# A change to a kernel

A Trainium2 kernel in Tile for eight cores. Each change is traced through the code before it is run; then its result is given, and at the end why.

## The inputs

From the reference program:

~~~python
D_MODEL = 1024
BATCH = 1
SEQ = 256
DEPTH = 2
HG_HEADS = 4
HG_DK = 128
HG_DV = 128
HG_WIDTH = HG_HEADS * HG_DV
HG_CHUNK = 64
DA_HEADS = 4
DA_HEAD_DIM = 64
DA_V_DIM = 2 * DA_HEAD_DIM
DA_WIDTH = DA_HEADS * DA_V_DIM
Q_BLOCK = 128
D_FF = 2816
N_EXPERTS = 8
TOP_K = 2
D_FF_EXPERT = 3584
N_DENSE = (DEPTH + 1) // 2
N_MOE = DEPTH // 2
ADA_CHUNKS = 6
EPS = 1e-6
IN_SIZES = (HG_HEADS * HG_DK, HG_HEADS * HG_DK, HG_WIDTH, HG_WIDTH,
            DA_HEADS * 2 * DA_HEAD_DIM, DA_HEADS * 2 * DA_HEAD_DIM, DA_WIDTH,
            D_MODEL, D_MODEL)
D_IN = sum(IN_SIZES)
kernel_name = "hybrid_hgrn2_diffattn_moe_adaln"
_drawn_inputs = setup_float32
def setup_float32(seed: int = 0) -> dict:
    key = jax.random.key(0)
    ks = jax.random.split(key, 24)
    f32 = jnp.float32
    D = D_MODEL
    def nrm(k, shape, scale):
        return jax.random.normal(k, shape, f32) * scale
    def gain(k, shape):
        return 1.0 + 0.05 * jax.random.normal(k, shape, f32)
    return {
        "x": nrm(ks[0], (BATCH, SEQ, D), 1.0),
        "c": nrm(ks[1], (BATCH, D), 1.0),
        "ada_w": nrm(ks[2], (DEPTH, D, ADA_CHUNKS * D), 0.5 * D ** -0.5),
        "ada_b": nrm(ks[3], (DEPTH, ADA_CHUNKS * D), 0.02),
        "norm_mix_g": gain(ks[4], (DEPTH, D)),
        "norm_ffn_g": gain(ks[5], (DEPTH, D)),
        "w_in": nrm(ks[6], (DEPTH, D, D_IN), D ** -0.5),
        "hgrn_lb_logits": nrm(ks[7], (DEPTH, HG_HEADS * HG_DK), 0.5),
        "hgrn_norm_g": gain(ks[8], (DEPTH, HG_DV)),
        "da_qnorm_g": gain(ks[9], (DEPTH, DA_HEAD_DIM)),
        "da_knorm_g": gain(ks[10], (DEPTH, DA_HEAD_DIM)),
        "da_lambda": nrm(ks[11], (DEPTH, 4, DA_HEAD_DIM), 0.1),
        "da_subln_g": gain(ks[12], (DEPTH, DA_V_DIM)),
        "w_branch_a": nrm(ks[13], (DEPTH, HG_WIDTH, D), HG_WIDTH ** -0.5),
        "w_branch_b": nrm(ks[14], (DEPTH, DA_WIDTH, D), DA_WIDTH ** -0.5),
        "w_out": nrm(ks[15], (DEPTH, D, D), D ** -0.5),
        "ffn_w1": nrm(ks[16], (N_DENSE, D, D_FF), D ** -0.5),
        "ffn_w3": nrm(ks[17], (N_DENSE, D, D_FF), D ** -0.5),
        "ffn_w2": nrm(ks[18], (N_DENSE, D_FF, D), D_FF ** -0.5),
        "moe_router": nrm(ks[19], (N_MOE, D, N_EXPERTS), D ** -0.5),
        "moe_w1": nrm(ks[20], (N_MOE, N_EXPERTS, D, D_FF_EXPERT), D ** -0.5),
        "moe_w3": nrm(ks[21], (N_MOE, N_EXPERTS, D, D_FF_EXPERT), D ** -0.5),
        "moe_w2": nrm(ks[22], (N_MOE, N_EXPERTS, D_FF_EXPERT, D), D_FF_EXPERT ** -0.5),
    }
def setup_float32(seed=0):
    import zlib
    import numpy as np
    out = dict(_drawn_inputs(seed))
    spreads = {}
    factors = {'hgrn_norm_g': 4.492,
     'da_qnorm_g': 5.262,
     'da_knorm_g': 4.406,
     'da_lambda': 2.669,
     'da_subln_g': 4.607}
    for name, (base, spread) in spreads.items():
        noise = np.random.default_rng([zlib.crc32(name.encode()), seed]).standard_normal(out[name].shape)
        drawn = base * np.exp(spread * noise) if base else spread * noise
        out[name] = __import__('jax').numpy.asarray(drawn.astype(out[name].dtype))
    for name, factor in factors.items():
        out[name] = (out[name] * factor).astype(out[name].dtype)
    return out
def setup_inputs():
    return {k: jnp.asarray(v).astype(jnp.bfloat16) for k, v in setup_float32(0).items()}
~~~

## The kernel

This version passes the check below. Parts that the changes do not touch are left out, as marked.

~~~python
import math
import numpy as np
import ml_dtypes
import concourse.bass as bass
from concourse import mybir
G8 = [list(range(8))]
BF = mybir.dt.bfloat16
FH = mybir.dt.float16
F32 = mybir.dt.float32
I32 = mybir.dt.int32
A = mybir.ActivationFunctionType
O = mybir.AluOpType
X = mybir.AxisListType.X
CORES = ("core_a", "core_b", "hbm")
EPS = 1e-6
NEG = -1e30
LV = [256, 128, 64, 32, 16, 8, 4, 2]
RING = 15
SET_LN = "natural_log_exp_and_others"
SET_SILU = "silu_and_others"
def input_shard_spec():
    return {
# ... lines 23 to 34 left out
        "moe_w2": (None, CORES, None, None),
    }
def _tables():
    b = np.zeros((128, 708), np.float32)
    b[:, 0:128] = np.eye(128)
    b[0:64, 128:192] = 1.0
    b[64:128, 192:256] = 1.0
    b[:, 256:384] = np.triu(np.ones((128, 128)), 1)
    b[:, 384:512] = np.arange(1, 129)[None, :]
    s = np.arange(128)[:, None] % 32
    t = np.arange(32)[None, :]
    for i, B in enumerate([32, 16, 8, 4, 2]):
        h = B // 2
        b[:, 512 + 32 * i:544 + 32 * i] = (s // B == t // B) & (s % B < h) & (t % B >= h)
    b[:, 672:704] = s == t
    b[:, 704:708] = np.arange(128)[:, None] // 32 == np.arange(4)[None, :]
    per = np.zeros((8, 128, 8 + 384), np.float32)
    for r in range(8):
        per[r, :, r] = 1.0
        slope = 2.0 ** (-8.0 * (r % 4 + 1) / 4)
        q = np.arange(128)[:, None]
        k = np.arange(256)[None, :]
        d0 = q - k[:, :128]
        d1 = q + 128 - k
        per[r, :, 8:136] = np.where(d0 >= 0, -slope * d0, NEG)
        per[r, :, 136:392] = np.where(d1 >= 0, -slope * d1, NEG)
    return b.astype(ml_dtypes.bfloat16), per.astype(ml_dtypes.bfloat16)
def kernel(tc, ins, outs):
    nc = tc.nc
    V, S, P, T = nc.vector, nc.scalar, nc.gpsimd, nc.tensor
    out = outs[0]
    pid = nc.partition_id()
    cb, cper = _tables()
    tb_b = nc.inline_tensor(cb, name="tabb")
    tb_p = nc.inline_tensor(cper, name="tabp")
    with tc.sbuf_pool(name="cst", bufs=1) as cst, \
            tc.sbuf_pool(name="wk", bufs=1) as wk, \
# ... lines 72 to 74 left out
        def psum(dt=F32):
            return pp.tile([128, 512 if dt == F32 else 1024], dt, name="psb", tag="psb")
        warm_tile = ppw.tile([128, 512], F32, name="warm")
        keep = tc.keep_in_program_order
        def warm(n, marker=None, prev=None):
            for i in range(n):
                m = keep(T.matmul(warm_tile[:], zeros[:, 0:128], zeros[:, 0:512], start=True, stop=True))
                if i == 0 and prev is not None:
                    order_only(m, prev)
                if i == 0 and marker is not None:
                    after(m, marker)
        def after(inst, marker):
            if marker is not None:
                tc.add_manual_dep(inst.ins, marker.ins.name, mybir.DependencyInfo(mybir.DependencyClass.Sync, mybir.DependencyReason.DATA),
                                  reason="weight stream pacing")
        acts, pend = [], []
        def order_only(inst, prev):
            tc.add_manual_dep(inst.ins, prev.ins.name, mybir.DependencyInfo(mybir.DependencyClass.NoSync, mybir.DependencyReason.SCHED_ONLY),
                              reason="activation table order")
        def act(*a, **kw):
            inst = S.activation(*a, **kw)
            for p in pend:
                order_only(inst, p)
            acts.append(inst)
            if len(acts) > 3:
                pend.clear()
            return inst
        def table(name):
            inst = S.preload_act_table_set(name)
            for p in acts[-10:]:
                order_only(inst, p)
            acts.clear()
            pend[:] = [inst]
# ... lines 108 to 110 left out
        def done(*keys):
            consumed.update(keys)
        def ring(key):
            if key not in ring_tiles:
                order.append(key)
                ring_tiles[key] = rg.tile([128, 4096], BF, name="ring", tag="ring")
            return ring_tiles[key]
        def kp(ap):
            return ap.rearrange("(k p) c -> p k c", p=128)
        def view(key, n, c, off=0):
            return ring(key)[:, off:off + n * c].rearrange("p (k c) -> p k c", c=c)
        pieces = []
        def piece(key, off, n, c, src, parts=128):
            pieces.append((key, off, n, c, src, parts))
        def add_ada(l):
            src = kp(ins["ada_w"][l])
            for h in range(0, 8, 2):
                piece(f"ada{l}{h // 4}", 768 * (h % 4), 2, 768, src[:, h:h + 2])
        def add_win(l):
            src = kp(ins["w_in"][l])
            base = (pid % 4) * 128 + (pid // 4) * 2048
            step = 8 - 4 * l
            for j in (1, 0, 2, 3):
                for h in range(0, 8, step):
                    piece(f"wA{l}", 1024 * j + 128 * h, step, 128, src[:, h:h + step, bass.ds(base + 512 * j, 128)])
            for j in range(2):
                for h in range(0, 8, step):
                    piece(f"wB{l}", 1024 * j + 128 * h, step, 128, src[:, h:h + step, bass.ds(pid * 128 + 3584 + 1024 * j, 128)])
        def add_out(l):
            piece(f"wB{l}", 2048, 4, 128, kp(ins["w_branch_a"][l]))
            piece(f"wB{l}", 2560, 4, 128, kp(ins["w_branch_b"][l]))
            piece(f"wB{l}", 3072, 8, 128, ins["w_out"][l].rearrange("(p k) c -> p k c", k=8))
        def add_gu(c):
            for nm, w in (("g", "moe_w1"), ("u", "moe_w3")):
                n = 1 if c < 3 else 2
                for h in range(0, 8, n):
                    piece(f"{nm}{c}", 512 * h, n, 512, kp(ins[w][0, 0])[:, h:h + n, 512 * c:512 * c + 512])
# ... lines 148 to 154 left out
        for h in range(2):
            piece("f2", 1024 * h, 1, 1024, ins["ffn_w2"][0, 128 * h:128 * h + 128].unsqueeze(1))
        piece("f2", 2048, 1, 1024, ins["ffn_w2"][0, 256:352].unsqueeze(1), 96)
        add_win(1)
        add_out(1)
# ... lines 160 to 167 left out
        ptr = [0]
        def stream(us, marker=None):
            while ptr[0] < len(pieces):
                key, off, k, c, src, parts = pieces[ptr[0]]
                us -= k * max(c * 2, 512) * parts / 360e3
                if us < 0 or key not in ring_tiles and len(order) >= RING and order[len(order) - RING] not in consumed:
                    return
                ptr[0] += 1
                dst = view(key, k, c, off)
                if parts < 128:
                    dst = dst[0:parts]
                after(nc.sync.dma_start(out=dst, in_=src), marker)
        table(SET_LN)
        crow = cst.tile([8, 128], BF, name="crow")
        zeros = cst.tile([128, 512], BF, name="zeros")
        V.memset(zeros[:], 0.0)
        rows = cst.tile([128, 128], BF, name="rows")
        V.memset(rows[:], 0.0)
        cB = cst.tile([128, 708], BF, name="cB")
        cP = cst.tile([128, 392], BF, name="cP")
        nc.sync.dma_start(out=crow[:], in_=ins["c"][0].rearrange("(k p) -> k p", p=128))
        nc.scalar.dma_start(out=cB[:, 0:128], in_=tb_b[:, 0:128])
        stream(3.4)
        R_AB, R_NM, R_NF, R_HG, R_SL, R_LB, R_QN, R_KN, R_LV = 8, 20, 36, 52, 54, 56, 58, 60, 62
        nc.scalar.dma_start(out=rows[8:20, :], in_=ins["ada_b"].rearrange("l (j p) -> (l j) p", p=128))
        nc.scalar.dma_start(out=rows[20:36, :], in_=ins["norm_mix_g"].rearrange("l (j p) -> (l j) p", p=128))
        nc.scalar.dma_start(out=rows[36:52, :], in_=ins["norm_ffn_g"].rearrange("l (j p) -> (l j) p", p=128))
        xes = tc.sbuf_pool(name="entry", bufs=1)
        xe = xes.__enter__()
        xt = xe.tile([128, 2, 1024], BF, name="xt")
        nc.sync.dma_start(out=xt[:], in_=ins["x"][0].rearrange("(t p) d -> p t d", p=128))
        stream(1.1)
        nc.sync.dma_start(out=cB[:, 128:708], in_=tb_b[:, 128:708])
        nc.sync.dma_start(out=cP[:], in_=tb_p[bass.ds(pid, 1)].rearrange("o p c -> (o p) c"))
        rows2 = cst.tile([128, 128], BF, name="rows2")
        P.memset(rows2[:], 0.0)
        nc.gpsimd.dma_start(out=rows2[52:54, :], in_=ins["hgrn_norm_g"][:, :])
        nc.gpsimd.dma_start(out=rows2[54:56, :], in_=ins["da_subln_g"][:, :])
        nc.gpsimd.dma_start(out=rows2[56:58, :], in_=ins["hgrn_lb_logits"][:, :])
        for R_, nm in ((R_QN, "da_qnorm_g"), (R_KN, "da_knorm_g")):
            nc.gpsimd.dma_start(out=rows2[R_:R_ + 2, :].rearrange("l (h d) -> l h d", h=2),
                                in_=ins[nm][:, :].unsqueeze(1).broadcast_to([2, 2, 64]))
        nc.gpsimd.dma_start(out=rows2[62:70, 0:64], in_=ins["da_lambda"].rearrange("l a d -> (l a) d"))
        rt = cst.tile([128, 8], BF, name="rt")
        nc.gpsimd.dma_start(out=rt[:], in_=ins["moe_router"][0])
        stream(1.5)
        ident = cB[:, 0:128]
        bones = cB[:, 128:256]
        triu = cB[:, 256:384]
        iota1 = cB[:, 384:512]
        maskt = cB[:, 512:704].rearrange("p (l t) -> p l t", t=32)
        abias = cP[:, 8:392]
        onest = cst.tile([128, 128], BF, name="onest")
        P.memset(onest[:], 1.0)
        ones = onest[:]
        onesf = cst.tile([128, 256], F32, name="onesf")
        P.memset(onesf[:], 1.0)
        epst = cst.tile([128, 1], F32, name="epst")
        V.memset(epst[:], EPS)
        idh = cst.tile([128, 128], FH, name="idh")
        V.tensor_copy(idh[:], ident)
        cF = cst.tile([128, 128], F32, name="cF")
        P.tensor_copy(cF[:], ident)
        vec = cst.tile([128, 128], F32, name="vec")
        ps = psum(dt=BF)
        T.transpose(ps[:, 0:8], crow[:], ident[0:8, 0:8])
        tmp = cst.tile([128, 4, 8], F32, name="cst_tmp")
        V.tensor_copy(tmp[:, 3], ps[:, 0:8])
# ... lines 236 to 238 left out
        cs = cst.tile([128, 8], FH, name="cs")
        V.tensor_tensor(cs[:], tmp[:, 3], tmp[:, 2], O.mult)
        ps = psum(dt=BF)
        T.transpose(ps[:, 0:128], rows[:], ident)
        V.tensor_copy(vec[:, 8:52], ps[:, 8:52])
        onehot = cst.tile([128, 8], F32, name="onehot")
        agt = {}
        for n, sh, dt in (("ada0", [128, 8, 6], F32), ("ada1", [128, 8, 6], F32), ("o", [128, 8, 256], FH), ("y", [128, 8, 256], FH),
                          ("x", [128, 8, 154], F32), ("f", [128, 8, 256], BF)):
            agt[n] = wk.tile(sh, dt, name="ag_" + n)
# ... lines 249 to 255 left out
        with tc.collective(replica_groups=G8, shared_outs=[t[:] for t in agt.values()], sems=nsem) as cc:
            sem_i = [0]
            pace = [None]
            def gather(name, src, repeat="R p f -> S p R f", rearrange=None, sizes=None):
                sem = cc.sems[sem_i[0]]
                sem_i[0] += 1
                dst = agv[name]
                if rearrange:
                    inc = cc.remote_dma_broadcast_einops(dst, src, remote_sem=sem, rearrange=rearrange)
                else:
                    inc = cc.remote_dma_broadcast_einops(dst, src, remote_sem=sem, repeat=repeat, sizes=sizes)
                cc.wait_inc(sem, inc, acquire=[dst])
                return dst
            def ada_layer(l, hook=None):
                ps = psum()
                keep(T.matmul(ps[:, 0:6], zeros[:, 0:128], zeros[:, 0:6], start=True, stop=False))
                for k in range(8):
                    if l == 0 and k == 6:
                        warm(4)
                    for j in range(6):
                        keep(T.matmul(ps[:, j:j + 1], view(f"ada{l}{k // 4}", 4, 768)[:, k % 4, 128 * j:128 * j + 128],
                                      cs[:, k:k + 1], start=False, stop=k == 7 and j == 5))
                done(f"ada{l}0", f"ada{l}1")
                mine = wk.tile([128, 6], F32, name="ada_m", tag=f"ada_m{l}")
                pace[0] = V.tensor_tensor(mine[:], ps[:, 0:6], vec[:, R_AB + 6 * l:R_AB + 6 * l + 6], O.add)
                full = gather(f"ada{l}", mine[:])
                hook and hook(cc.last_trigger)
                fv = full.rearrange("p r j -> p (r j)").rearrange("p (c k) -> p c k", k=8)
                res = cst.tile([128, 2, 8], F32, name=f"adaA{l}")
                V.scalar_tensor_tensor(res[:, 0], fv[:, 1], 1.0, vec[:, R_NM + 8 * l:R_NM + 8 * l + 8], O.add, O.mult)
                V.scalar_tensor_tensor(res[:, 1], fv[:, 4], 1.0, vec[:, R_NF + 8 * l:R_NF + 8 * l + 8], O.add, O.mult)
                shb = cst.tile([128, 2, 8], FH, name=f"shb{l}")
                V.tensor_copy(shb[:], fv[:, 0:4:3])
                own_t = cst.tile([128, 5, 8], F32, name=f"ownt{l}")
                oh = onehot[:].unsqueeze(1).broadcast_to([128, 2, 8])
                own_ops = [V.tensor_tensor(own_t[:, 0:2], res[:], oh, O.mult),
                           V.tensor_tensor(own_t[:, 2:4], fv[:, 2:6:3], oh, O.mult),
                           V.tensor_tensor(own_t[:, 4], fv[:, 3], onehot[:], O.mult)]
                own = cst.tile([128, 5], F32, name=f"own{l}")
                V.tensor_reduce(own[:], own_t[:], X, O.add)
                return dict(fv=fv, a=res, shb=shb, own=own, own_ops=own_ops)
            def start_rest(trig):
                trig = pace[0]
                order_only(V.tensor_copy(onehot[:], cP[:, 0:8]), trig)
                stream(11.8, trig)
                stream(5.4, trig)
            AD0 = ada_layer(0, start_rest)
            AD = {0: AD0}
            ps = psum(dt=BF)
            keep(T.transpose(ps[:, 0:128], rows2[:], ident))
            vec2 = V.tensor_copy(vec[:, 52:128], ps[:, 52:128])
            xsq = xe.tile([128, 2, 1024], BF, name="xsq")
            st = xe.tile([128, 4], F32, name="st")
            act(xsq[:, 0], xt[:, 0], A.Square, accum_out=st[:, 0:1])
            m = V.scalar_tensor_tensor(xsq[:, 1], xt[:, 1], 1.0, xt[:, 1], O.mult, O.mult, accum_out=st[:, 1:2])
            order_only(vec2, m)
            lamp = cst.tile([128, 4], F32, name="lamp")
            lams = cst.tile([128, 4], F32, name="lams")
            nlam = cst.tile([128, 2], F32, name="nlam")
            lvv = vec[:, R_LV:R_LV + 8].rearrange("p (l b) -> p l b", b=2)
            V.tensor_tensor(lamp[:], lvv[:, :, 0], lvv[:, :, 1], O.mult)
            lampb = cst.tile([128, 2, 4], BF, name="lampb")
# ... lines 318 to 321 left out
            xn = xe.tile([128, 2, 1024], FH, name="xn")
            for t in range(2):
                m = V.tensor_scalar(xn[:, t], xt[:, t], st[:, 2 + t:3 + t], None, O.mult)
            hT = xe.tile([128, 8, 256], FH, name="hT")
# ... lines 326 to 328 left out
            def hcol(k):
                b = 2 if k == 4 else k // 4
                o0 = 0 if k == 4 else 256 * (k % 4)
                return pts[b][:, o0:o0 + 256]
# ... lines 333 to 337 left out
            for i in range(2):
                keep(T.matmul(ps[:, 0:4], ones, lampb[:, i], start=i == 0, stop=i == 1))
            for k in (0, 5, 1, 6, 2, 7, 3, 4):
                pv = hcol(k)
# ... lines 342 to 346 left out
            for l in range(2):
                order_only(V.tensor_tensor(nlam[:, l:l + 1], lams[:, 2 * l + 1:2 * l + 2], lams[:, 2 * l:2 * l + 1], O.subtract), last)
                V.tensor_scalar(nlam[:, l:l + 1], nlam[:, l:l + 1], -lam_init[l], None, O.add)
            for m in AD0["own_ops"]:
                order_only(m, last)
            gq = cst.tile([128, 2], F32, name="gq")
            gsl = cst.tile([128, 2], F32, name="gsl")
            lb = cst.tile([128, 4], F32, name="lb")
            lnp = cst.tile([128, 1], F32, name="lnp")
            def small_vectors():
                V.tensor_scalar(gq[:], vec[:, R_QN:R_QN + 2], 0.125, None, O.mult)
                for l in range(2):
                    V.tensor_scalar(gsl[:, l:l + 1], vec[:, R_SL + l:R_SL + l + 1], 1.0 - lam_init[l], None, O.mult)
                V.tensor_tensor(lb[:, 0:1], vec[:, R_LB:R_LB + 1], vec[:, R_LB + 1:R_LB + 2], O.subtract)
                act(lb[:, 1:2], lb[:, 0:1], A.Exp)
                V.tensor_scalar(lb[:, 1:2], lb[:, 1:2], 1.0, None, O.add)
                V.reciprocal(lb[:, 2:3], lb[:, 1:2])
                V.tensor_scalar(lb[:, 3:4], lb[:, 2:3], -1.0, 1.0, O.mult, O.add)
                V.tensor_scalar(lb[:, 2:3], lb[:, 2:3], 1e-30, None, O.add)
                act(lnp[:], lb[:, 3:4], A.Ln)
            xr = wk.tile([128, 256], F32, name="xr")
            def rstd_from(dst, src, n):
                act(dst, src, A.Ln, scale=1.0 / n, bias=epst[:])
                return act(dst, dst, A.Exp, scale=-0.5)
            def bcast_rstd(full, tag):
                tot = wk.tile([128, 2], F32, name="tot", tag="tot" + tag)
                V.tensor_reduce(tot[:], full[:, :, 0:2].rearrange("p r t -> p t r"), X, O.add)
                act(tot[:], tot[:], A.Ln, scale=1.0 / 1024, bias=epst[:])
                rep = wk.tile([128, 2, 128], FH, name="rep", tag="rep")
                act(rep[:], tot[:].unsqueeze(2).broadcast_to([128, 2, 128]), A.Exp, scale=-0.5)
                def finish():
                    ps = psum()
                    for t in range(2):
                        keep(T.matmul(ps[:, 128 * t:128 * t + 128], rep[:, t], idh[:], start=True, stop=True))
                    R = wk.tile([128, 256], F32, name="R", tag="R")
                    if tag == "f":
                        V.tensor_copy(R[:], ps[:, 0:256])
                    else:
                        act(R[:], ps[:, 0:256], A.Copy)
                    return R
                return finish
            def send_x(a_own, fill):
                pay = wk.tile([128, 130], F32, name="pay", tag="pay")
                V.tensor_scalar(pay[:].bitcast(FH)[:, 4:260], xr[:], a_own, None, O.mult)
                sq = wk.tile([128, 256], BF, name="sqx", tag="sqx")
                act(sq[:], xr[:], A.Square)
                ps = psum()
                for t in range(2):
                    T.matmul(ps[:, t:t + 1], sq[:, 128 * t:128 * t + 128], ones[:, 0:1], start=True, stop=True)
                warm(fill)
                pace[0] = V.tensor_copy(pay[:, 0:2], ps[:, 0:2])
                return gather("x", pay[:])
            def sigmoid(dst, x, prev):
                order_only(act(dst, x, A.Exp, scale=-1.0), prev)
                V.tensor_scalar(dst, dst, 1e18, 1.0, O.min, O.add)
                act(dst, dst, A.Ln)
                act(dst, dst, A.Exp, scale=-1.0)
            def proj_bias(l, sh):
                psb = psum()
                for j in range(6):
                    w_ = view(f"wA{l}", 8, 128, 1024 * j) if j < 4 else view(f"wB{l}", 8, 128, 1024 * (j - 4))
                    for k in range(8):
                        keep(T.matmul(psb[:, j:j + 1], w_[:, k], sh[:, k:k + 1], start=k == 0, stop=k == 7))
                bias = wk.tile([128, 6], F32, name="pbias")
                V.tensor_copy(bias[:], psb[:, 0:6])
                nbias = wk.tile([128, 6], F32, name="pnbias")
                V.tensor_scalar(nbias[:], bias[:], -1.0, None, O.mult)
                return bias, nbias
            def mixer(l, hsrc, R, bias_sh):
                z = wk.tile([128, 256], F32, name="z", tag="z")
                qkv = wk.tile([128, 3, 256], FH, name="qkv", tag="qkv")
                bias = None
                def wcol(j):
                    return view(f"wA{l}", 8, 128, 1024 * j) if j < 4 else view(f"wB{l}", 8, 128, 1024 * (j - 4))
# ... lines 421 to 424 left out
                def block_g():
                    gate_mm.append(psum())
                    block_mm(3, gate_mm[0])
                def block_mm(j, ps, off=0, mid=None):
                    for i, k in enumerate((0, 1, 5, 2, 6, 3, 7, 4)):
                        if mid is not None and i == 6:
                            mid()
                        keep(T.matmul(ps[:, off:off + 256], wcol(j)[:, k], hsrc[:, k, 0:256], start=i == 0, stop=i == 7))
# ... lines 433 to 435 left out
                R = Rbox[0] if Rbox else None
                if R is None:
                    za = wk.tile([128, 256], F32, name="za")
                    act(za[:], pz[:, 0:256], A.Abs)
                    mza = V.tensor_copy(z[:], pz[:, 0:256])
                else:
                    zr = wk.tile([128, 256], F32, name="zr")
# ... lines 443 to 448 left out
                for p_ in pa + [ps4]:
                    T.matmul(p_[:, 0:1], ident, ones[:, 0:1], start=True, stop=True)
                def z_bias(prev=None):
                    if R is None:
                        return prev
                    m = V.tensor_scalar(z[:], zr[:], bias[:, 1:2], None, O.add)
                    if prev is not None:
                        order_only(m, prev)
                    return m
                def z_abs(dst):
                    keep(act(dst, zr[:], A.Abs, bias=bias[:, 1:2]))
                def evac(wk, a, prev=None, dve=False):
# ... lines 461 to 463 left out
                    else:
                        t = wk.tile([128, 256], F32, name="evqv", tag=f"evqv{a}")
# ... lines 466 to 476 left out
                def branch_mm(j):
                    block_mm(j, ps4, 256 * (j - 4))
                def gate(wk, prev):
                    gs = wk.tile([128, 256], F32, name="gs_h")
# ... lines 481 to 483 left out
                    else:
                        gt = wk.tile([128, 256], F32, name="gt_h")
                        order_only(V.tensor_tensor(gt[:], pg[:, 0:256], R[:], O.mult), prev)
                        keep(act(gs[:], gt[:], A.Exp, scale=-1.0, bias=nbias[:, 3:4]))
                    prev = yield
                    order_only(V.tensor_scalar(gs[:], gs[:], 1e18, 1.0, O.min, O.add), prev)
                    keep(act(gs[:], gs[:], A.Ln))
                    prev = yield
# ... lines 492 to 494 left out
                    else:
                        m = V.scalar_tensor_tensor(gs[:], gt[:], bias[:, 3:4], gs[:], O.add, O.mult)
                    order_only(m, prev)
                    yield gs
                op = wk.tile([128, 256], FH, name="op", tag="op")
                with tc.If(pid < 4) as cmp:
                    with tc.sbuf_pool(name=f"hgp{l}", bufs=1, reuse_waits="tile") as ph:
                        hg_body(l, z, z_bias, (za[:], mza) if l == 0 else z_abs, qkv, evac, gate, block_g, branch_mm, op, pa, ph)
# ... lines 503 to 508 left out
                sg = wk.tile([128, 2, 256], F32, name="sg", tag="sg")
# ... lines 510 to 512 left out
                else:
                    m = V.tensor_tensor(sg[:], ps4[:].rearrange("p (a t) -> p a t", a=2), R[:].unsqueeze(1).broadcast_to([128, 2, 256]), O.mult)
                    yield m
                    for i in range(2):
# ... lines 517 to 530 left out
                ya = wk.tile([128, 2, 256], F32, name="ya", tag="ya")
                V.tensor_tensor(ya[:, 0], psA[:, 0:256], sg[:, 0], O.mult)
                V.tensor_tensor(ya[:, 1], psB[:, 0:256], sg[:, 1], O.mult)
                yb = wk.tile([128, 256], FH, name="yb", tag="yb")
# ... lines 535 to 545 left out
            def head_norm(wk, o, n, lhsT, gain, dst, ps, tag, prev=None):
                sq = wk.tile([128, 256], BF, name="hsq", tag="hsq" + tag)
                act(sq[:], o, A.Square)
                keep(T.matmul(ps[:, 0:256], lhsT, sq[:], start=True, stop=True))
                rs = wk.tile([128, 256], F32, name="hrs", tag="hrs" + tag)
                rstd_from(rs[:], ps[:, 0:256], n)
                V.scalar_tensor_tensor(dst, o, gain, rs[:], O.mult, O.mult)
                return ps
            def hg_body(l, zt, z_bias, z_abs, qkv, evac, gate, block_g, branch_mm, op, pa, wk):
# ... lines 555 to 558 left out
                a = wk.tile([128, 4, 256], F32, name="hga")
# ... lines 560 to 569 left out
                kd = wk.tile([128, 256], F32, name="hgkd")
                f = wk.tile([128, 256], F32, name="hgf")
                b2 = wk.tile([128, 2, 256], F32, name="hgb")
                if l == 0:
                    V.tensor_tensor_scan(b2[:, 1], onesf[:], ls, 0.0, O.mult, O.add)
                    keep(act(f[:], ls, A.Exp))
                    m = V.tensor_tensor(kd[:], ls, z, O.subtract)
                    evac(wk, 1, m)
                    keep(act(qkv[:, 0], kd[:], A.Exp))
                else:
# ... lines 580 to 584 left out
                    keep(act(qkv[:, 0], kd[:], A.Exp, bias=lnp[:]))
                    V.tensor_tensor_scan(b2[:, 1], onesf[:], ls, 0.0, O.mult, O.add)
                m = V.tensor_scalar(b2[:, 0], b2[:, 1], -1.0, None, O.mult)
                psv = pa[1][:].bitcast(FH)[:, 512:1024]
# ... lines 589 to 591 left out
                D = wk.tile([128, 7, 256], F32, name="hgD")
                F = wk.tile([128, 7, 256], FH, name="hgF")
                Wl = wk.tile([128, 8, 256], FH, name="hgW")
                def halves(tile, h, mid):
                    n = 128 // h
                    ps_ = tile.shape[1] * 256
                    if mid:
                        return bass.AP(tile[:].tensor, h - 1, [[ps_, 128], [2 * h, n], [256, 2], [0, h]])
                    return bass.AP(tile[:].tensor, 0, [[ps_, 128], [2 * h, n], [256 + h, 2], [1, h]])
                def lv(t, i, h):
                    return t[:, i].rearrange("p (n a b) -> p n a b", a=2, b=h)
# ... lines 603 to 606 left out
                STt = wk.tile([128, 384], FH, name="hgST")
# ... lines 608 to 615 left out
                vt = wk.tile([128, 2, 128], FH, name="vt_h")
# ... lines 617 to 648 left out
                Gm = wk.tile([128, 6, 2, 32], F32, name="hgG")
                V.tensor_tensor(Gm[:], Gv, maskt.unsqueeze(2).broadcast_to([128, 6, 2, 32]), O.mult)
                Gr = wk.tile([128, 2, 32], FH, name="hgGr")
                with nc.allow_low_precision(reason="the masks are disjoint: one term of each sum is not zero"):
                    mGr = V.tensor_reduce(Gr[:], Gm[:].rearrange("p l t c -> p t c l"), X, O.add)
                Sd = wk.tile([128, 2, 128], FH, name="hgSd")
                mSd = V.tensor_tensor(Sd[:].rearrange("p t (j c) -> p t j c", c=32), Gr[:].unsqueeze(2).broadcast_to([128, 2, 4, 32]),
                                cB[:, 704:708].unsqueeze(1).unsqueeze(3).broadcast_to([128, 2, 4, 32]), O.mult)
                gg.send(mGr)
                gs = gg.send(mSd)
                pso = pa[1]
# ... lines 660 to 663 left out
                sq = wk.tile([128, 256], BF, name="hsqh")
                keep(act(sq[:], pso[:, 0:256], A.Square))
                og = wk.tile([128, 256], F32, name="og_h")
                V.scalar_tensor_tensor(og[:], pso[:, 0:256], vec[:, R_HG + l:R_HG + l + 1], gs[:], O.mult, O.mult)
                ps = psS
                T.matmul(ps[:, 0:256], ones, sq[:], start=True, stop=True)
                rs = wk.tile([128, 256], F32, name="hrsh")
                rstd_from(rs[:], ps[:, 0:256], 128)
                warm(4)
                V.tensor_tensor(op[:], og[:], rs[:], O.mult)
            def da_body(l, zt, z_bias, qkv, evac, branch_mm, op, pa, wk):
                z_bias()
                qn = wk.tile([128, 256], FH, name="qn")
                kn = wk.tile([128, 256], FH, name="kn")
                psk = head_norm(wk, zt[:], 64, bones, vec[:, R_KN + l:R_KN + l + 1], kn[:], pa[0], "k")
                qlast = evac(wk, 0, dve=True)
                psq = head_norm(wk, qkv[:, 1], 64, bones, gq[:, l:l + 1], qn[:], pa[1], "q")
                pav = psum()
                psv = pav[:].bitcast(FH)
# ... lines 683 to 686 left out
                vt = wk.tile([128, 2, 128], FH, name="vt_d")
                m = V.tensor_copy(vt[:], psv[:, 0:256].rearrange("p (t c) -> p t c", t=2))
                mx = wk.tile([128, 4], F32, name="mx")
                lsum = wk.tile([128, 4], F32, name="lsum")
                pe = wk.tile([128, 2, 384], F32, name="pexp")
                for ps in (psk, psq):
                    keep(T.matmul(ps[:, 0:384], ident, abias, start=True, stop=False))
                for c in range(2):
                    pr = slice(64 * c, 64 * c + 64)
# ... lines 696 to 705 left out
                rl = wk.tile([128, 4], F32, name="rl")
                V.reciprocal(rl[:], lsum[:])
                V.scalar_tensor_tensor(rl[:, 2:4], rl[:, 2:4], nlam[:, l:l + 1], lsum[:, 0:2], O.mult, O.mult)
                dg = wk.tile([128, 2, 128], FH, name="dg")
                w = wk.tile([128, 384], FH, name="wda")
# ... lines 711 to 717 left out
                wT = wk.tile([128, 384], FH, name="wT")
# ... lines 719 to 722 left out
                sq = wk.tile([128, 256], BF, name="hsqo")
                act(sq[:], pso[:, 0:256], A.Square)
                ps = psq
                T.matmul(ps[:, 0:256], ones, sq[:], start=True, stop=True)
                og = wk.tile([128, 256], F32, name="og_d")
                V.tensor_scalar(og[:], pso[:, 0:256], gsl[:, l:l + 1], None, O.mult)
                rs = wk.tile([128, 256], F32, name="hrso")
# ... lines 730 to 732 left out
            mx0 = mixer(0, hT, None, None)
            stream(3.4, next(mx0))
            cw = [128, 128, 96]
            def fw(i):
                return view(("f1", "f3")[i], 8, 352)
            ps = psum(dt=BF)
            for t in range(2):
                keep(T.transpose(ps[:, 128 * t:128 * t + 128], xt[:, t, bass.ds(pid * 128, 128)], ident))
            xr_ps = ps
            V.tensor_copy(agt["x"][:].bitcast(FH)[:, :, 260:261], AD0["shb"][:, 1].unsqueeze(2))
            warm(3)
            ytrig = next(mx0)
            stream(3.5, ytrig)
            AD[1] = AD1 = ada_layer(1)
            order_only(V.tensor_copy(xr[:], xr_ps[:, 0:256]), pace[0])
            warm(4)
            next(mx0)
            xes.__exit__(None, None, None)
            xa32 = send_x(AD0["own"][:, 1:2], 4)
            stream(12.0, pace[0])
            xa = agt["x"][:].bitcast(FH)[:, :, 4:261]
            warm(2)
            Rf = bcast_rstd(xa32, "f")
            with tc.sbuf_pool(name="ffp", bufs=1, reuse_waits="tile") as wf:
                table(SET_SILU)
                fb = wf.tile([128, 6], F32, name="fb")
                hid = wf.tile([128, 3, 256], BF, name="hid")
                mk = None
                for j in range(3):
                    c = cw[j]
                    tt = wf.tile([128, 2, 256], F32, name="ftt", tag=f"ftt{j}")
# ... lines 764 to 775 left out
                fo = wf.tile([128, 8, 256], BF, name="fo")
# ... lines 777 to 787 left out
                fr = gather("f", fo[:], rearrange="R p S f -> S p R f")
                stream(3.4, fo_last)
                pb1 = proj_bias(1, AD1["shb"][:, 0])
                warm(4)
            ps = psum()
            for r in range(8):
                keep(T.matmul(ps[:, 0:256], ident, fr[:, r], start=r == 0, stop=r == 7))
            V.scalar_tensor_tensor(xr[:], ps[:, 0:256], AD0["own"][:, 3:4], xr[:], O.mult, O.add)
            xa32 = send_x(AD1["own"][:, 0:1], 7)
            stream(14.0, pace[0])
            mx1 = mixer(1, xa, lambda: bcast_rstd(xa32, "m"), pb1)
            stream(3.3, next(mx1))
            stream(3.7, next(mx1))
            next(mx1)
            pay = wk.tile([128, 154], F32, name="payr")
            xa2 = wk.tile([128, 256], FH, name="xa2")
            V.tensor_scalar(xa2[:], xr[:], AD1["own"][:, 1:2], None, O.mult)
            sq = wk.tile([128, 256], BF, name="sqx", tag="sqx")
            act(sq[:], xr[:], A.Square)
            shr = wk.tile([128, 128], FH, name="shr")
            V.tensor_copy(shr[:], AD1["own"][:, 4:5].broadcast_to([128, 128]))
            pst = psum(dt=FH)
            for t in range(2):
# ... lines 811 to 813 left out
            for t in range(2):
                T.matmul(psl[:, 9 * t:9 * t + 8], xa2[:, 128 * t:128 * t + 128], rt[:], start=True, stop=True)
                T.matmul(psl[:, 9 * t + 8:9 * t + 9], sq[:, 128 * t:128 * t + 128], ones[:, 0:1], start=True, stop=True)
            pxt = psum()
            for t in range(2):
# ... lines 819 to 823 left out
            xrT = wk.tile([128, 256], F32, name="xrT")
# ... lines 825 to 827 left out
            with tc.sbuf_pool(name="moe", bufs=1, reuse_waits="tile") as wm:
# ... lines 829 to 831 left out
                red = wm.tile([128, 27], F32, name="red")
                mred = V.tensor_reduce(red[:, 0:26], rf[:, :, 128:154].rearrange("p r c -> p c r"), X, O.add)
                rv = red[:, 0:18].rearrange("p (t c) -> p t c", c=9)
                rstd = wm.tile([128, 2], F32, name="mrstd")
                rstd_from(rstd[:], rv[:, :, 8], 1024)
                ow3 = wm.tile([128, 3, 8], F32, name="ow3")
                V.tensor_tensor(ow3[:], red[:].rearrange("p (a c) -> p a c", c=9)[:, :, 0:8], onehot[:].unsqueeze(1).broadcast_to([128, 3, 8]), O.mult)
                own3 = wm.tile([128, 3], F32, name="own3")
                V.tensor_reduce(own3[:], ow3[:], X, O.add)
                warm(4, mred)
                lg = wm.tile([128, 2, 8], F32, name="lg")
                for t in range(2):
                    V.scalar_tensor_tensor(lg[:, t], rv[:, t, 0:8], rstd[:, t:t + 1], red[:, 18:26], O.mult, O.add)
                m8 = wm.tile([128, 2, 8], F32, name="m8")
                for t in range(2):
                    V.max(m8[:, t], lg[:, t])
                rr = wm.tile([128, 2, 4], F32, name="rr")
                for t in range(2):
                    V.scalar_tensor_tensor(rr[:, t, 0:1], own3[:, t:t + 1], rstd[:, t:t + 1], own3[:, 2:3], O.mult, O.add)
                msk = wm.tile([128, 2], BF, name="msk")
# ... lines 852 to 859 left out
                pm = wm.tile([128, 4], F32, name="pm")
                V.scalar_tensor_tensor(pm[:, 0:2], psp[:, 0:2], 1.0, msk[:], O.add, O.mult)
                cnt = wm.tile([128, 3], I32, name="cnt")
                cov = wm.tile([128, 1], F32, name="cov")
                Psel = wm.tile([128, 2, 128], FH, name="Psel")
# ... lines 865 to 878 left out
                yov = wm.tile([128, 2, 1024], BF, name="yov")
                after(P.memset(yov[:], 0.0), mred)
                mzero = wm.tile([128, 512], BF, name="mzero")
                P.memset(mzero[:], 0.0)
                hE = wm.tile([128, 8, 128], BF, name="hE")
                def select(dst, P_, banks=None):
                    for h in range(2):
                        ps = banks[h] if banks else psum()
                        for k in range(4):
                            for t in range(2):
                                T.matmul(ps[:, 128 * k:128 * k + 128], rx[:, 4 * h + k, 128 * t:128 * t + 128], P_[:, t], start=t == 0, stop=t == 1)
                        if h == 0 and not banks:
                            for k in range(4):
                                act(dst[:, k], ps[:, 128 * k:128 * k + 128], A.Identity, bias=AD1["fv"][:, 3, k:k + 1])
                        else:
                            V.tensor_tensor(dst[:, 4 * h:4 * h + 4], ps[:].rearrange("p (k c) -> p k c", k=4),
                                            AD1["fv"][:, 3, 4 * h:4 * h + 4].unsqueeze(2).broadcast_to([128, 4, 128]), O.add)
# ... lines 896 to 901 left out
                def ptrans(off, bank=None):
                    Pc = wm.tile([128, 2, 128], BF, name="Pc", tag="Pc")
                    for t in range(2):
                        V.tensor_scalar(Pc[:, t], iota1, pm[:, off + t:off + t + 1], rr[:, t, 3:4], O.is_equal, O.mult)
                    psc = bank[:].bitcast(BF) if bank else psum(dt=BF)
                    for t in range(2):
                        T.transpose(psc[:, 128 * t:128 * t + 128], Pc[:, t], ident)
                    PT = wm.tile([128, 256], BF, name="PT", tag=f"PT{off}")
                    V.tensor_copy(PT[:], psc[:, 0:256])
                    return PT
                PT = ptrans(0)
                hm = wm.tile([128, 28, 128], BF, name="hm")
                for c in range(7):
                    wgu = (view(f"g{c}", 8, 512), view(f"u{c}", 8, 512))
                    for h in range(2):
# ... lines 917 to 924 left out
                        sl = wm.tile([128, 256], F32, name="msl", tag=f"msl{h}")
# ... lines 926 to 941 left out
                yT = wm.tile([128, 8, 128], BF, name="yT")
# ... lines 943 to 950 left out
                ysl = wm.tile([128, 1024], BF, name="ysl")
                ym = wm.tile([128, 2, 1024], BF, name="ym")
# ... lines 953 to 971 left out
                zb = wm.tile([128, 2, 128], BF, name="zb")
# ... lines 973 to 979 left out
def overflow(tc, nc, ins, wm, banks, pm, rstd, rr, iota1, select, ptrans, yov, g2c, cF):
    V, S, T = nc.vector, nc.scalar, nc.tensor
    with tc.sbuf_pool(name="ovf", bufs=1, reuse_waits="tile") as wo:
        P2 = wo.tile([128, 2, 128], FH, name="P2")
        for t in range(2):
            V.tensor_scalar(P2[:, t], iota1, pm[:, 2 + t:3 + t], rstd[:, t:t + 1], O.is_equal, O.mult)
        h2 = wo.tile([128, 8, 128], FH, name="h2")
# ... lines 987 to 989 left out
        zero = wo.tile([128, 512], BF, name="ozero")
# ... lines 991 to 993 left out
        with tc.For_i(0, 3584, 128) as f:
            wx = wo.tile([128, 2, 8, 128], BF, name="owx")
            for i, nm in enumerate(("moe_w1", "moe_w3")):
                nc.sync.dma_start(out=wx[:, i], in_=ins[nm][0, 0].rearrange("(k p) c -> p k c", p=128)[:, :, bass.ds(f, 128)])
            wd = wo.tile([128, 1024], BF, name="owd")
# ... lines 999 to 1002 left out
            sl = wo.tile([128, 128], F32, name="osl")
            S.activation(sl[:], ps[:, 0:128], A.Silu)
            hx = wo.tile([128, 128], BF, name="ohx")
# ... lines 1006 to 1010 left out
        ys = wo.tile([128, 1024], BF, name="oys")
        g2r = wo.tile([128, 8, 128], F32, name="og2r")
        V.tensor_copy(g2r[:], g2c.unsqueeze(2).broadcast_to([128, 8, 128]))
        for n in range(2):
# ... lines 1015 to 1017 left out
            g2s = wo.tile([128, 512], F32, name="og2s", tag=f"og2s{n}")
# ... lines 1019 to 1025 left out
~~~

## The check

Each version is built for the chip and then run in the instruction-level simulator with its race detector on. The run must end, and the outputs must be finite and agree with the reference within bounds. A version can fail by a data race, a semaphore race, a deadlock, NaN or inf, wrong values, a read of memory that it has not written, or a refusal by the build. The simulator fills memory that was never written with NaN and refuses most reads of bytes that still belong to an earlier tile. Tile gives a tile its slot at its first write; tiles of one tag take their slots in the order in which the code first writes them, while other ready work may be reordered; a deadlock over slots is found when the kernel is built. The race detector takes semaphore waits and drains, with what follows from them, as order. Queue order serves between TensorE's matmuls and transposes, except in the row-tile case below; on another engine it does not order a compute instruction's write after an earlier compute instruction's read, whatever the distance. It also counts as data races, when nothing orders them, two engines on one PSUM bank and 32-partition quadrant, reads included; two matmuls from different row tiles of one tiling mode into one bank and quadrant; and two Pool instructions in which different Q7 cores both read or both write the same 16 partitions, the cores being counted from each operand's start partition. A wait on an engine's compute instruction covers its earlier compute instructions. Most reads of SBUF or PSUM bytes last written under another tensor's name are refused, padding included.

## Change 1, to the kernel above

~~~diff
--- before.py
+++ after.py
@@ -35,29 +35,21 @@
         "moe_w2": (None, CORES, None, None),
     }
 def _tables():
-    b = np.zeros((128, 708), np.float32)
+    b = np.zeros((128, 324), np.float32)
     b[:, 0:128] = np.eye(128)
-    b[0:64, 128:192] = 1.0
-    b[64:128, 192:256] = 1.0
-    b[:, 256:384] = np.triu(np.ones((128, 128)), 1)
-    b[:, 384:512] = np.arange(1, 129)[None, :]
     s = np.arange(128)[:, None] % 32
     t = np.arange(32)[None, :]
     for i, B in enumerate([32, 16, 8, 4, 2]):
         h = B // 2
-        b[:, 512 + 32 * i:544 + 32 * i] = (s // B == t // B) & (s % B < h) & (t % B >= h)
-    b[:, 672:704] = s == t
-    b[:, 704:708] = np.arange(128)[:, None] // 32 == np.arange(4)[None, :]
-    per = np.zeros((8, 128, 8 + 384), np.float32)
+        b[:, 128 + 32 * i:160 + 32 * i] = (s // B == t // B) & (s % B < h) & (t % B >= h)
+    b[:, 288:320] = s == t
+    b[:, 320:324] = np.arange(128)[:, None] // 32 == np.arange(4)[None, :]
+    per = np.zeros((8, 128, 264), np.float32)
     for r in range(8):
-        per[r, :, r] = 1.0
+        per[r, :, 256 + r] = 1.0
         slope = 2.0 ** (-8.0 * (r % 4 + 1) / 4)
-        q = np.arange(128)[:, None]
-        k = np.arange(256)[None, :]
-        d0 = q - k[:, :128]
-        d1 = q + 128 - k
-        per[r, :, 8:136] = np.where(d0 >= 0, -slope * d0, NEG)
-        per[r, :, 136:392] = np.where(d1 >= 0, -slope * d1, NEG)
+        d = np.arange(128)[:, None] + 128 - np.arange(256)[None, :]
+        per[r, :, 0:256] = np.where(d >= 0, -slope * d, NEG)
     return b.astype(ml_dtypes.bfloat16), per.astype(ml_dtypes.bfloat16)
 def kernel(tc, ins, outs):
     nc = tc.nc
@@ -183,7 +175,7 @@
         V.memset(zeros[:], 0.0)
         rows = cst.tile([128, 128], BF, name="rows")
         V.memset(rows[:], 0.0)
-        cB = cst.tile([128, 708], BF, name="cB")
+        cB = cst.tile([128, 324], BF, name="cB")
         cP = cst.tile([128, 392], BF, name="cP")
         nc.sync.dma_start(out=crow[:], in_=ins["c"][0].rearrange("(k p) -> k p", p=128))
         nc.scalar.dma_start(out=cB[:, 0:128], in_=tb_b[:, 0:128])
@@ -197,8 +189,8 @@
         xt = xe.tile([128, 2, 1024], BF, name="xt")
         nc.sync.dma_start(out=xt[:], in_=ins["x"][0].rearrange("(t p) d -> p t d", p=128))
         stream(1.1)
-        nc.sync.dma_start(out=cB[:, 128:708], in_=tb_b[:, 128:708])
-        nc.sync.dma_start(out=cP[:], in_=tb_p[bass.ds(pid, 1)].rearrange("o p c -> (o p) c"))
+        nc.sync.dma_start(out=cB[:, 128:324], in_=tb_b[:, 128:324])
+        nc.sync.dma_start(out=cP[:, 128:392], in_=tb_p[bass.ds(pid, 1)].rearrange("o p c -> (o p) c"))
         rows2 = cst.tile([128, 128], BF, name="rows2")
         P.memset(rows2[:], 0.0)
         nc.gpsimd.dma_start(out=rows2[52:54, :], in_=ins["hgrn_norm_g"][:, :])
@@ -212,16 +204,25 @@
         nc.gpsimd.dma_start(out=rt[:], in_=ins["moe_router"][0])
         stream(1.5)
         ident = cB[:, 0:128]
-        bones = cB[:, 128:256]
-        triu = cB[:, 256:384]
-        iota1 = cB[:, 384:512]
-        maskt = cB[:, 512:704].rearrange("p (l t) -> p l t", t=32)
-        abias = cP[:, 8:392]
+        cC = cst.tile([128, 384], BF, name="cC")
+        bones, triu, iota1 = cC[:, 0:128], cC[:, 128:256], cC[:, 256:384]
+        maskt = cB[:, 128:320].rearrange("p (l t) -> p l t", t=32)
+        abias = cP[:, 0:384]
         onest = cst.tile([128, 128], BF, name="onest")
         P.memset(onest[:], 1.0)
         ones = onest[:]
         onesf = cst.tile([128, 256], F32, name="onesf")
         P.memset(onesf[:], 1.0)
+        P.memset(bones, 0.0)
+        for h in range(2):
+            P.memset(cC[64 * h:64 * h + 64, 64 * h:64 * h + 64], 1.0)
+        iotaf = xe.tile([128, 129], F32, name="iotaf")
+        V.tensor_tensor_scan(iotaf[:, 0:128], onesf[:, 0:128], onesf[:, 0:128], 0.0, O.mult, O.add)
+        V.tensor_copy(iota1, iotaf[:, 0:128])
+        idio = xe.tile([128, 128], F32, name="idio")
+        V.tensor_tensor(idio[:], iotaf[:, 0:128], ident, O.mult)
+        V.tensor_reduce(iotaf[:, 128:129], idio[:], X, O.add)
+        V.tensor_scalar(triu, iotaf[:, 0:128], iotaf[:, 128:129], None, O.is_gt)
         epst = cst.tile([128, 1], F32, name="epst")
         V.memset(epst[:], EPS)
         idh = cst.tile([128, 128], FH, name="idh")
@@ -296,9 +297,10 @@
                 return dict(fv=fv, a=res, shb=shb, own=own, own_ops=own_ops)
             def start_rest(trig):
                 trig = pace[0]
-                order_only(V.tensor_copy(onehot[:], cP[:, 0:8]), trig)
+                order_only(V.tensor_copy(onehot[:], cP[:, 384:392]), trig)
+                P.tensor_copy(cP[:, 0:128], cP[:, 256:384])
                 stream(11.8, trig)
-                stream(5.4, trig)
+                stream(5.8, trig)
             AD0 = ada_layer(0, start_rest)
             AD = {0: AD0}
             ps = psum(dt=BF)
@@ -653,7 +655,7 @@
                     mGr = V.tensor_reduce(Gr[:], Gm[:].rearrange("p l t c -> p t c l"), X, O.add)
                 Sd = wk.tile([128, 2, 128], FH, name="hgSd")
                 mSd = V.tensor_tensor(Sd[:].rearrange("p t (j c) -> p t j c", c=32), Gr[:].unsqueeze(2).broadcast_to([128, 2, 4, 32]),
-                                cB[:, 704:708].unsqueeze(1).unsqueeze(3).broadcast_to([128, 2, 4, 32]), O.mult)
+                                cB[:, 320:324].unsqueeze(1).unsqueeze(3).broadcast_to([128, 2, 4, 32]), O.mult)
                 gg.send(mGr)
                 gs = gg.send(mSd)
                 pso = pa[1]
~~~

### Trace

1. The diff, hunk by hunk.
 - `_tables`: `b` shrinks to 324 columns (identity 0:128, masks 128:288, `s == t` 288:320, quadrant one-hot 320:324). `per` becomes 264 columns (bias 0:256, one-hot 256:264).
 - `cB` tile: 708 to 324 columns.
 - Loads: `cB[:, 128:324]` and `cP[:, 128:392]`.
 - Constants: new tile `cC` [128, 384] holds `bones`, `triu` and `iota1`. It is filled by Pool memsets and Vector work through the new entry tiles `iotaf` and `idio`. `maskt` and `abias` move.
 - `start_rest`: `onehot` is read from `cP[:, 384:392]`, a Pool copy fills `cP[:, 0:128]`, and a stream budget goes from 5.4 to 5.8.
 - `hg_body`: the one-hot slice becomes `cB[:, 320:324]`.

2. Table offsets. For i = 0 the mask sits at 128:160, for i = 2 at 192:224, for i = 4 at 256:288. `s == t` follows at 288:320 and the one-hot at 320:324. `maskt = cB[:, 128:320]` has 192 columns, which are 6 levels of 32, as `[128, 6, 2, 32]` needs. The one-hot slice has 4 columns. Both DMAs of `cB` together cover 0:324, so every column has a writer under the name `cB`.

3. Is the attention bias rebuilt correctly? The DMA puts `per` columns 0:256 in `cP[:, 128:384]` and 256:264 in `cP[:, 384:392]`. The old second block used d1 = q + 128 - k over 256 columns, which is the new `d`. The old first block used q - k for k below 128. In `d`, column 128 + k gives q + 128 - 128 - k = q - k, so `cP[:, 256:384]` equals the old first block. `P.tensor_copy(cP[:, 0:128], cP[:, 256:384])` copies it: k = 0 gives q, k = 127 gives q - 127. Source and destination are disjoint, and both start at partition 0. `abias` reads 0:384, the first third from Pool and the rest from the DMA, and Tile tracks both writers. The values agree.

4. Is the generated `iota1` right? `tensor_tensor_scan` with `O.mult, O.add` over ones from 0.0 gives 1, 2, ..., 64, ..., 128. bf16 holds integers up to 128 exactly. The old table was `np.arange(1, 129)`. They are equal.

5. Is `triu` right, diagonal included? `idio` keeps `iotaf` only on the diagonal of `ident`, so its row sum is p + 1 in fp32, written to `iotaf[:, 128:129]`. `is_gt` then compares c + 1 with p + 1 and yields 1 for c > p. Row 0 is 0, 1, 1, ...; row 64 starts its ones at column 65; row 127 is all zero. That is `np.triu(..., 1)`. The scalar is [128, 1] fp32 and every input starts at partition 0, so no Vector instruction here mixes quadrants. Column 128 of `iotaf` is written before it is read. These are Vector read-after-writes, for which the Trainium skill asks a semaphore; the tiles are tracked, so Tile supplies one.

6. Who writes `bones`? `P.memset(bones, 0.0)` covers all 128 partitions by 128 columns. The loop then writes `cC[0:64, 0:64]` and `cC[64:128, 64:128]` with ones. The result is the old block diagonal. `onesf` is written by Pool before Vector scans it, a tracked cross-engine dependency. Pool does not wait on Vector in this block, so no cycle appears.

7. Space. `cB` loses 768 bytes per partition and `cC` adds 768. `iotaf` adds 516 and `idio` 512 before padding, in the entry pool, which stays open through the first mixer. The ring alone is 15 × 8192 = 122880 bytes. The constants, gathered buffers, entry tiles and `hgp` tiles printed are large too, but parts of `mixer` and `hg_body` are left out, so a total cannot be formed. A risk remains, not a finding.

8. Do Pool's cores stay on their own partitions? The check counts cores from each operand's start partition. In `P.memset(bones, 0.0)`, start 0, core 4 writes partitions 64 to 79. For h = 0, start 0, cores 0 to 3 write 0 to 63. For h = 1, start 64, core 0 writes 64 to 79 and core 3 writes 112 to 127. So partitions 64 to 127 are written by different cores in the first and last memset. The Trainium skill's GPSIMD page states that consecutive Pool instructions are not a barrier between Q7 cores: core 0 may begin the h = 1 ones while core 4 still writes zeros.
 Is that pair ordered? The bytes overlap, so Tile records a write-after-write and can place a wait. A wait there would also cover the earlier memsets of `onest` and `onesf`.

9. Are the neighbours after it ordered? The next Pool instruction printed is `P.tensor_copy(cF[:], ident)`, start 0. Its core 4 writes partitions 64 to 79 of `cF`, while core 0 of the h = 1 memset writes 64 to 79 of `cC`. The check's wording is about both writing the same 16 partitions, with no mention of the same bytes. `cF` shares no bytes with `cC`; its only printed dependency is the `ident` DMA, which waits on none of these memsets. No printed line makes Pool wait for the h = 1 memset before this copy. Program order on Pool does not serve, by the same page.

10. Remaining places. `order_only(V.tensor_copy(onehot[:], cP[:, 384:392]), trig)` reads the one-hot columns loaded by DMA. `stream(5.8, trig)` still obeys the ring test `order[len(order) - RING] not in consumed`, so pacing alone changes. The later `cP` copy in `start_rest` starts at partition 0, so its cores match those of the ordinary Pool work.

11. Forecast. The arithmetic, offsets and first writers close. The riskiest access is the memset of `cC[64:128, 64:128]`, which shifts Q7 cores by four against every other printed Pool instruction. Its overlap with the zero fill is tracked, but the following `cF` copy has no printed wait on it. Space in the entry pool is a lesser risk. A data race between Pool instructions is the likeliest first failure; it depends on the detector applying its partition rule without a byte overlap and on no builder wait falling between the two.

Verdict before the run: it fails with a data race (chance of passing: 42 in 100).

### Result

The version passed the check.

## Why change 1 passed

A near version was refused by the build:

~~~text
ValueError: Not enough space for pool "ovf" with 20.25 kb per partition, max_allocated=0 in MemoryType.SB. There was 19.46875 kb per partition left
Pool allocated at kernel.py:984
~~~

From that version to this one:

~~~diff
--- before.py
+++ after.py
@@ -217,8 +217,8 @@
         for h in range(2):
             P.memset(cC[64 * h:64 * h + 64, 64 * h:64 * h + 64], 1.0)
-        iotaf = cst.tile([128, 129], F32, name="iotaf")
+        iotaf = xe.tile([128, 129], F32, name="iotaf")
         V.tensor_tensor_scan(iotaf[:, 0:128], onesf[:, 0:128], onesf[:, 0:128], 0.0, O.mult, O.add)
         V.tensor_copy(iota1, iotaf[:, 0:128])
-        idio = cst.tile([128, 128], F32, name="idio")
+        idio = xe.tile([128, 128], F32, name="idio")
         V.tensor_tensor(idio[:], iotaf[:, 0:128], ident, O.mult)
         V.tensor_reduce(iotaf[:, 128:129], idio[:], X, O.add)
~~~

The place that could most easily have broken is space in SBUF. The change adds two scratch tiles, `iotaf` ([128, 129] F32, 516 bytes per partition) and `idio` ([128, 128] F32, 512 bytes), while `cB` and the new `cC` cancel: 384 BF columns leave one and make up the other, 768 bytes.

The near version took both from `cst`, which is open for the whole kernel. The build then refused pool "ovf": 20.25 kb wanted, 19.46875 kb left, short by 0.78125 kb, which is 800 bytes. The two tiles hold 1028 bytes before padding, more than the shortfall.

The passing version writes `iotaf = xe.tile(...)` and `idio = xe.tile(...)`. The pool `xe` is closed by `xes.__exit__(None, None, None)`, before the `ffp`, `moe` and `ovf` pools open, so the scratch is gone by then. `triu` and `iota1`, which later code reads, live in `cC` in `cst`, and the Vector lines that use the scratch stand well before that exit. The rule, from the message, is that a pool must fit beside every pool still open.

The copied bias block and the generated constants equal the old tables, as steps 3 to 6 worked out.

The trace in hindsight. The false step is the forecast in step 11, which expected a data race where the run reported none. It rested on step 9, which paired the h = 1 memset, `P.memset(cC[64 * h:64 * h + 64, 64 * h:64 * h + 64], 1.0)`, with `P.tensor_copy(cF[:], ident)` through partitions 64 to 79 alone, while noting that the two share no bytes. Step 9 read the check rightly: its Q7 clause names different cores on the same 16 partitions and does not ask for shared bytes. What kept this pair from being reported is not shown, since neither the schedule nor the waits that Tile placed are printed. Step 8's pair does share bytes, in one tile, so Tile tracks it; that should have been closed there, since Tile generates the semaphores for tracked dependencies. Step 11 made its forecast depend on no wait falling between the memset and the `cF` copy, which the printed code cannot show.

Step 7 named the entry pool but stopped at "a total cannot be formed". The printed `xes.__exit__` shows that the scratch costs nothing once the later pools open; only its fit during the first mixer stayed open. The 768-byte exchange was counted correctly.

To carry over. When constants loaded from a table become constants computed on chip, check which pool holds the scratch and whether each later pool fits beside every pool still open. For Pool instructions on shifted start partitions, look for a wait or a drain between any two in which different cores both read or both write the same 16 partitions, whether or not they share bytes; where the schedule is not printed, the question stays open.
